# A change to a kernel

A Trainium2 kernel in Tile for eight cores. Each change is traced through the code before it is run; then its result is given, and at the end why.

## The inputs

From the reference program:

~~~python
D_MODEL = 2048
BATCH = 1
SEQ = 256
DEPTH = 2
SB_HEADS = 8
SB_HEAD_DIM = 128
SB_WIDTH = SB_HEADS * SB_HEAD_DIM
QUERY_BLOCK = 128
SSM_WIDTH = D_MODEL // 4
SSM_GROUP = 16
SSM_GROUPS = SSM_WIDTH // SSM_GROUP
SSM_STATE = 64
SCAN_CHUNK = 128
DT_MIN = 1e-3
DT_MAX = 1e-1
MEM_TOKENS = 256
MEM_HEADS = 4
MEM_HEAD_DIM = 128
MEM_WIDTH = MEM_HEADS * MEM_HEAD_DIM
N_BRANCHES = 3
IN_WIDTH = 3 * SB_WIDTH + SSM_WIDTH + MEM_WIDTH + N_BRANCHES * D_MODEL
D_FF = ((8 * D_MODEL + 3 * 256 - 1) // (3 * 256)) * 256
DN_ALPHA = (2 * DEPTH) ** 0.25
DN_BETA = (8 * DEPTH) ** -0.25
LN_EPS = 1e-5
kernel_name = "hybrid_sb_s5_mem_deepnorm"
~~~

The reference program's inputs, by name, type and shape, before any split over the cores:

~~~text
x: bfloat16 [1, 256, 2048]
mem: bfloat16 [1, 256, 2048]
w_in: bfloat16 [2, 2048, 10240]
b_in: bfloat16 [2, 10240]
sb_w_out: bfloat16 [2, 1024, 2048]
ssm_lambda_re: bfloat16 [2, 32, 64]
ssm_lambda_im: bfloat16 [2, 32, 64]
ssm_log_dt: bfloat16 [2, 32]
ssm_b_re: bfloat16 [2, 32, 64, 16]
ssm_b_im: bfloat16 [2, 32, 64, 16]
ssm_c_re: bfloat16 [2, 32, 16, 64]
ssm_c_im: bfloat16 [2, 32, 16, 64]
ssm_d: bfloat16 [2, 512]
ssm_w_glu: bfloat16 [2, 512, 1024]
ssm_w_out: bfloat16 [2, 512, 2048]
mem_w_kv: bfloat16 [2, 2048, 1024]
mem_w_out: bfloat16 [2, 512, 2048]
w_o: bfloat16 [2, 2048, 2048]
ln1_g: bfloat16 [2, 2048]
ln1_b: bfloat16 [2, 2048]
ffn_w_gate_up: bfloat16 [2, 2048, 11264]
ffn_w_down: bfloat16 [2, 5632, 2048]
ln2_g: bfloat16 [2, 2048]
ln2_b: bfloat16 [2, 2048]
~~~

## The kernel

This version passes the check below. Parts that the changes do not touch are left out, as marked.

~~~python
from contextlib import ExitStack
import concourse.bass as bass
import concourse.tile as tile
from concourse import mybir
BF = mybir.dt.bfloat16
F32 = mybir.dt.float32
I32 = mybir.dt.int32
AL = mybir.AluOpType
AF = mybir.ActivationFunctionType
X = mybir.AxisListType.X
ALL = ("core_a", "core_b", "hbm")
GROUPS = [list(range(8))]
D = 2048
ALPHA = 4.0 ** 0.25
EPS = 1e-5
FF = 5632
FFC = 704
TWO_PI = 6.2831845
INV_2PI = 0.15915494309189535
MAGIC = 12582912.0
SCALE = 128.0 ** -0.5
def input_shard_spec():
# ... lines 23 to 39 left out
def kernel(tc, ins, outs):
    nc = tc.nc
    V, S, PE, G, SP = nc.vector, nc.scalar, nc.tensor, nc.gpsimd, nc.sync
# ... lines 43 to 54 left out
    ):
        ctx = ExitStack()
        EN = mybir.EngineType
        ctx.enter_context(tc.manual_schedule(engines={EN.PE, EN.DVE, EN.Activation}))
        bulk = []
        DEPTH = 3
        def load1(dst, src):
            i = SP.dma_start(out=dst, in_=src)
            if len(bulk) >= DEPTH:
                tc.add_manual_dep(
                    i.ins, bulk[-DEPTH].ins.name,
                    mybir.DependencyInfo(mybir.DependencyClass.Sync, mybir.DependencyReason.DATA),
                    reason="few loads in flight",
                )
            bulk.append(i)
        def load(dst, src, step=None):
            n = dst.shape[1]
            step = step or n
            for k in range(0, n, step):
                load1(dst[:, k:k + step], src[:, k:k + step])
        RING = 32
        opened = []
        def exchange(dst, src, stream, **pattern):
            exchanges([(dst, src)], stream, **pattern)
        def exchanges(pairs, stream, **pattern):
            with tc.collective(replica_groups=GROUPS, shared_outs=[d for d, _ in pairs],
                               sems=2 * len(pairs) if opened else RING, stream=stream) as cc:
                opened.append(cc)
                incs = [cc.remote_dma_broadcast_einops(d, s, remote_sem=cc.sems[2 * i], local_sem=cc.sems[2 * i + 1], **pattern)
                        for i, (d, s) in enumerate(pairs)]
                for i, (d, s) in enumerate(pairs):
                    cc.wait_inc(cc.sems[2 * i + 1], nc.gpsimd.remote_dma_broadcast_local_sem_inc, acquire_for_writing=[s])
                    cc.wait_inc(cc.sems[2 * i], incs[i], acquire=[d])
        def acc(name="acc"):
            return pacc.tile([128, 512], F32, name=name, tag="acc")
        boot = wp.tile([128, 3, 4096], BF, name="boot", tag="wdn")
        memT = boot[:, 0, :].rearrange("p (r k t) -> p r k t", r=8, k=16)
        own = ap.tile([64, D], BF, name="own", tag="hbuf")
        for h in range(2):
            load1(own[h * 16:h * 16 + 16, :], ins["x"][0, bass.ds(pid * 16 + 128 * h, 16), :])
        load1(own[32:64, :], ins["mem"][0])
        ident = cp.tile([128, 128], BF, name="ident")
        G.memset(ident[:], 1.0)
        G.affine_select(out=ident[:], in_=ident[:], pattern=[[-1, 128]], compare_op=AL.is_equal,
                        fill=0.0, base=0, channel_multiplier=1)
        mth = cp.tile([128, 128], F32, name="mth")
        G.memset(mth[:], 1.0)
        G.affine_select(out=mth[:], in_=mth[:], pattern=[[-1, 128]], compare_op=AL.is_gt,
                        fill=-1.0, base=0, channel_multiplier=1)
        jvi = cp.tile([128, 42], I32, name="jvi")
        G.iota(jvi[:, 0:9], pattern=[[1, 9]], base=0, channel_multiplier=0)
        G.iota(jvi[:, 9:42], pattern=[[1, 33]], base=-1, channel_multiplier=0)
        jv = cp.tile([128, 42], F32, name="jv")
        same = cp.tile([128, 16, 8], F32, name="same")
        G.memset(same[:], 1.0 / D)
        G.affine_select(out=same[:], in_=same[:], pattern=[[-8, 16], [0, 8]], compare_op=AL.is_ge,
                        fill=0.0, base=0, channel_multiplier=1)
        G.affine_select(out=same[:], in_=same[:], pattern=[[8, 16], [0, 8]], compare_op=AL.is_ge,
                        fill=0.0, base=7, channel_multiplier=-1)
        erow = cp.tile([1, 129], F32, name="erow")
        G.memset(erow[:, 0:128], 1.0)
        G.memset(erow[:, 128:129], 4.0 * EPS)
        nhalf = cp.tile([128, 1], F32, name="nhalf")
        V.memset(nhalf[:], -0.5)
        ones = cp.tile([128, 1], F32, name="ones")
        V.memset(ones[:], 1.0)
        warm = cp.tile([128, 1], F32, name="warm")
        S.activation(warm[:], ones[:], AF.Exp)
        W = [dict(), dict()]
        def win(l):
            return ins["w_in"][l].rearrange("(k p) e -> p k e", p=128)
        def load_u(l):
            t = W[l]["u"] = wp.tile([128, 16, 64], BF, name="wu", tag="wu")
            load(t[:], win(l)[:, :, bass.ds(pid * 64 + 3072, 64)])
        def load_qkv(l, which):
            if "qkv" not in W[l]:
                W[l]["qkv"] = wp.tile([128, 3, 16, 128], BF, name="wqkv", tag="wqkv")
            for t in which:
                load(W[l]["qkv"][:, t], win(l)[:, :, bass.ds(pid * 128 + 1024 * t, 128)], 8)
        def load_kv(l):
            t = W[l]["kv"] = wp.tile([128, 16, 128], BF, name="wkv", tag="wkv")
            load(t[:], ins["mem_w_kv"][l].rearrange("(p k) e -> p k e", k=16))
        def load_qm(l):
            t = W[l]["qm"] = wp.tile([128, 16, 128], BF, name="wqm", tag="wqm")
            load(t[:], win(l)[:, :, bass.ds(head * 128 + 3584, 128)], 8)
        def load_gate(l, b):
            t = W[l][f"g{b}"] = wp.tile([128, 16, 256], BF, name=f"wg{b}", tag=f"wg{b}")
            load(t[:], win(l)[:, :, bass.ds(pid * 256 + 4096 + 2048 * b, 256)], 4)
        def load_small(l):
            w = W[l]
            blk = ap.tile([128, 40, 256], BF, name="wsmall", tag="hbuf")
            w["glu"] = blk[0:64, 0:8, :]
            glu = ins["ssm_w_glu"][l].rearrange("(r p) e -> p r e", p=64)
            load(blk[0:64, 0:8, 0:128], glu[:, :, bass.ds(head * 128, 128)])
            load(blk[0:64, 0:8, 128:256], glu[:, :, bass.ds(head * 128 + 512, 128)])
            w["sb"] = blk[:, 8:16, :]
            load(w["sb"], ins["sb_w_out"][l].rearrange("(k p) e -> p k e", p=128), 4)
            w["mem"] = blk[:, 20:24, :]
            load(w["mem"], ins["mem_w_out"][l].rearrange("(k p) e -> p k e", p=128))
            w["ssm"] = blk[:, 16:20, :]
            load(w["ssm"], ins["ssm_w_out"][l].rearrange("(k p) e -> p k e", p=128))
            w["o"] = blk[:, 24:40, :].rearrange("p (j n) e -> p j (n e)", j=2)
            for j in range(2):
                for n in range(0, D, 1024):
                    load1(w["o"][:, j, n:n + 1024], ins["w_o"][l][j * 128:j * 128 + 128, n:n + 1024])
        def load_gu(l, blocks, parts=(0, 1)):
            src = ins["ffn_w_gate_up"][l].rearrange("(k p) e -> p k e", p=128)
            for b in blocks:
                if b < 2:
                    for i in parts:
                        n = ("gate", "up")[i]
                        t = W[l][f"{n}{b}"] = wp.tile([128, 16, 256], BF, name=f"w{n}{b}", tag=("wga", "wg")[b] + str(i))
                        load(t[:], src[:, :, bass.ds(pid * FFC + FF * i + 256 * b, 256)], 4)
                else:
                    t = W[l]["gu2"] = wp.tile([128, 16, 384], BF, name="wgu2", tag="wqkv")
                    for i in range(2):
                        load(t[:, :, 192 * i:192 * i + 192], src[:, :, bass.ds(pid * FFC + FF * i + 512, 192)], 4)
        def load_down(l):
            t = W[l]["down"] = wp.tile([128, 6, D], BF, name="wdown", tag="wdn")
            src = ins["ffn_w_down"][l]
            for i in range(5):
                for n in range(0, D, 1024):
                    load1(t[:, i, n:n + 1024], src[i * 128:i * 128 + 128, n:n + 1024])
            load1(t[0:64, 5, :], src[640:704, :])
        P = [dict(), dict()]
        srow = cp.tile([4, 2 * 128 + 2], BF, name="srow")
        brow = boot[0:4, 1, :].rearrange("p (i c) -> p i c", i=2)
        cn = cp.tile([64, 2, 2, 2, 64], BF, name="cn")
        prow = boot[32:34, 1, 0:1536].rearrange("l (r p) -> l r p", r=12)
        col = cp.tile([128, 24], F32, name="col")
        lnp = cp.tile([128, 4, 2, 256], BF, name="lnp")
        LN = ("ln1_g", "ln2_g", "ln1_b", "ln2_b")
        def load_ssm_params():
            for i, n in enumerate(("ssm_lambda_re", "ssm_lambda_im")):
                S.dma_start(out=srow[:, i * 128:i * 128 + 128], in_=ins[n].rearrange("l (q g) p -> (l q) (g p)", q=2))
            S.dma_start(out=srow[:, 256:258], in_=ins["ssm_log_dt"].rearrange("l (q g) -> (l q) g", q=2))
            for i, n in enumerate(("ssm_b_re", "ssm_b_im")):
                S.dma_start(out=brow[:, i], in_=ins[n].rearrange("l (q g) p c -> (l q) (g p c)", q=2))
            for i, n in enumerate(("ssm_c_re", "ssm_c_im")):
                S.dma_start(out=cn[:, i, :, 0, :], in_=ins[n].rearrange("l g c p -> (g c) l p"))
        def load_params():
            b_in = ins["b_in"]
            SP.dma_start(out=prow[:, 0, 0:64], in_=b_in[:, bass.ds(pid * 64 + 3072, 64)])
            SP.dma_start(out=prow[:, 1:4, :], in_=b_in[:, 0:3072].rearrange("l (t p) -> l t p", t=3)[:, :, bass.ds(pid * 128, 128)])
            SP.dma_start(out=prow[:, 5:11, :].rearrange("l (b j) p -> l b (j p)", b=3),
                        in_=b_in[:, 4096:10240].rearrange("l (b p) -> l b p", b=3)[:, :, bass.ds(pid * 256, 256)])
            SP.dma_start(out=prow[:, 4, :], in_=b_in[:, bass.ds(head * 128 + 3584, 128)])
            SP.dma_start(out=prow[:, 11, 0:64], in_=ins["ssm_d"][:, :])
        def load_ln():
            for i, n in enumerate(LN):
                for l in range(2):
                    src = ins[n][l].rearrange("(c f) -> c f", c=8).unsqueeze(0).to_broadcast([16, 8, 256])
                    G.dma_start(out=lnp[:, i, l, :], in_=src)
                    P[l][n] = lnp[:, i, l]
        def load_xr():
            for h in range(2):
                xa[h] = ap.tile([128, 256], BF, name="xr", tag=f"xa{h}")
                src = ins["x"][0, bass.ds(pid * 16 + 128 * h, 16), :].rearrange("t (c f) -> (t c) f", c=8)
                G.dma_start(out=xa[h][:], in_=src)
        def prep_params():
            t = ptr.tile([128, 1024], BF, name="prt", tag="tr")
            for r in range(12):
                n = 64 if r in (0, 11) else 128
                PE.transpose(t[0:n, 2 * r:2 * r + 2], prow[:, r, 0:n], ident[32:34, 32:34])
            S.copy(col[0:64, :], t[0:64, 0:24])
            S.copy(col[64:128, 2:22], t[64:128, 2:22])
            G.tensor_scalar(col[:, 10:22], col[:, 10:22], 0.5, None, AL.mult)
            c = lambda r, l, n=128: col[0:n, 2 * r + l:2 * r + l + 1]
            for l in range(2):
                P[l].update(b_u=c(0, l, 64), b_q=c(1, l), b_k=c(2, l), b_v=c(3, l), b_qm=c(4, l), d=c(11, l, 64),
                            b_g=[[c(5 + 2 * b + j, l) for j in range(2)] for b in range(3)])
        pw = cp.tile([128, 3, 4, 9], F32, name="pw")
        cs = cp.tile([128, 2, 4, 42], F32, name="cs")
        sinS = cp.tile([128, 2, 4, 33], F32, name="sinS")
        bb = cp.tile([128, 2, 4, 16], F32, name="bb")
        mg = cp.tile([128, 4, 9], F32, name="mg")
        shared = {"pf": "mt2", "turns": "mt0", "tag": "me0", "tbg": "me1", "tav": "apt0", "tbv": "apt1",
                  "bd": "mt1"}
        f = lambda nm, shape, dt=F32: tp.tile(shape, dt, name=f"sp_{nm}", tag=shared.get(nm, f"sp_{nm}"), bufs=1)
        tables = {}
        def table_tiles(l, E):
            sw = tp.tile([128, 2, 2, 8, 64], BF, name="sw", tag="part", bufs=1)
            bd = f("bd", [128, 2, 2, 2, 64], BF)
            ck = cp.tile([128, 2, 2, 9, 64], BF, name="ck", tag="s_ck")
            decay = cp.tile([128, 2, 2, 17], F32, name="decay", tag="s_decay")
            tables[l] = sw, bd, ck, decay
            for t in (sw, ck, bd, decay):
                E.memset(t[:], 0.0)
        def prep_scalars():
            drow = f("drow", [4, 2, 64], BF)
            V.tensor_copy(drow[:], srow[:, 256:258].unsqueeze(2).to_broadcast([4, 2, 64]))
            t = ptr.tile([128, 1024], BF, name="srt", tag="tr")
# ... lines 247 to 265 left out
            def wrap(x):
                n = tp.tile([128, 4, 42], F32, name="sp_wr", tag="ath0", bufs=1)
                n = n[:, :, 0:x.shape[2]]
                V.tensor_scalar(n, x, MAGIC, None, AL.add)
                V.tensor_scalar(n, n, MAGIC, None, AL.subtract)
                V.tensor_sub(x, x, n)
# ... lines 272 to 314 left out
        def prep_tables(l):
            p = P[l]
            L = slice(2 * l, 2 * l + 2)
# ... lines 318 to 321 left out
            p["decay"] = decay
            def cplx(E, nm, dst, n, xr, xi, ar_, ai_, op):
                ta, tb = f("ta" + nm, [128, 2, 9, 16]), f("tb" + nm, [128, 2, 9, 16])
                E.tensor_tensor(ta[:, :, 0:n], xr, ar_, AL.mult)
                E.tensor_tensor(tb[:, :, 0:n], xi, ai_, AL.mult)
                for g in range(2):
                    for q in range(2):
                        c0 = (2 * q + g) * 16
                        E.tensor_tensor(dst[g * 64:g * 64 + 64, q, :, c0:c0 + 16],
                                        ta[g * 64:g * 64 + 64, q, 0:n], tb[g * 64:g * 64 + 64, q, 0:n], op)
            pk = lambda i, n: pw[:, i, L, 0:n].unsqueeze(3).to_broadcast([128, 2, n, 16])
            ex = lambda a, n: a.unsqueeze(2).to_broadcast([128, 2, n, 16])
            br_, bi_ = ex(bb[:, 0, L], 8), ex(bb[:, 1, L], 8)
            cplx(G, "g", sw[:, :, 0], 8, br_, bi_, pk(0, 8), pk(1, 8), AL.subtract)
            cplx(G, "g", sw[:, :, 1], 8, br_, bi_, pk(1, 8), pk(0, 8), AL.add)
            if l == 0:
                V.tensor_copy(cn[:, :, :, 1, :], cn[:, :, :, 0, :])
            cc_ = f("cc", [128, 2, 2, 16])
            for r in range(2):
                ct = ptr.tile([128, 1024], BF, name="ct", tag="tr")
# ... lines 342 to 346 left out
            cr_, ci_ = ex(cc_[:, 0], 9), ex(cc_[:, 1], 9)
            cplx(V, "v", ck[:, :, 0], 9, cr_, ci_, pk(0, 9), pk(1, 9), AL.subtract)
            yield
            cplx(V, "v", ck[:, :, 1], 9, cr_, ci_, pk(2, 9), pk(0, 9), AL.subtract)
# ... lines 351 to 357 left out
            wt = cp.tile([128, 16, 128], BF, name="wt", tag="s_wt")
            for hh in range(2):
                tps = ptr.tile([128, 1024], BF, name="wtp", tag="tr")
# ... lines 361 to 374 left out
            kp = cp.tile([128, 4, 64], BF, name="kp", tag="s_kp")
# ... lines 376 to 378 left out
            p["kp"] = kp
        def XT(xT, k):
            return xT[:, :, (k % 2) * 8 + k // 2, :]
        def gather_inputs():
            t = ptr.tile([128, 1024], BF, name="xt", tag="tr")
# ... lines 384 to 386 left out
            tm = ptr.tile([128, 1024], BF, name="mt", tag="tr")
            for k in range(16):
                PE.transpose(tm[:, k * 32:k * 32 + 32], own[32:64, k::16], ident[32:64, 32:64])
            xs = ap.tile([128, 2, 256], BF, name="xs", tag="kvs")
            for h, copy in enumerate((V.tensor_copy, S.copy)):
                copy(xs[:, h].rearrange("p (k t) -> p k t", k=16),
                     t[:, 0:512].rearrange("p (k h t) -> p h k t", k=16, h=2)[:, h])
            xT = boot[:, 2, :].rearrange("p (r f) -> p r f", r=8)
            ms = ap.tile([128, 512], BF, name="ms", tag="hm")
            S.copy(ms[:], tm[:, 0:512])
            exchanges([(xT, xs[:].rearrange("p h f -> p (h f)")), (memT.rearrange("p r k t -> p r (k t)"), ms[:])],
                      "x", repeat="R p f -> S p R f")
            return [xT.rearrange("p r (h k t) -> p h r k t", h=2, k=16)[:, h] for h in range(2)]
        xa = [None, None]
        class MemKV:
            def __init__(s, l):
                s.l = l
            def mm(s):
                ps = acc("kvps")
                for k in range(16):
                    PE.matmul(ps[:, 0:256], W[s.l]["kv"][:, k, :], memT[:, :, k, :], start=k == 0, stop=k == 15)
                mine = ap.tile([128, 256], BF, name="kvm", tag="lxo")
                S.copy(mine[:], ps[:, 0:256])
                s.every = ap.tile([128, 8, 256], BF, name="kva", tag=("recv", "xT0")[s.l], bufs=s.l + 1)
                exchange(s.every[:], mine[:], "kv", repeat="R p f -> S p R f")
            def sel(s):
                l = s.l
                sel = ap.tile([128, 2, 256], BF, name="kvs", tag="kvs")
                V.tensor_copy(sel[:, 0:1, :], s.every[:, bass.ds(head, 1), :])
                V.tensor_copy(sel[:, 1:2, :], s.every[:, bass.ds(head + 4, 1), :])
                km = cp.tile([128, 256], BF, name=f"km{l}")
                G.tensor_copy(km[:], sel[:, 0, :])
                vm = cp.tile([128, 2, 128], BF, name=f"vm{l}")
                t = ptr.tile([128, 1024], BF, name="vmt", tag="tr")
                for b in range(2):
                    PE.transpose(t[:, b * 128:(b + 1) * 128], sel[:, 1, b * 128:(b + 1) * 128], ident[:])
                S.copy(vm[:].rearrange("p a b -> p (a b)"), t[:, 0:256])
                P[l]["km"], P[l]["vm"] = km, vm
        class Layer:
            def __init__(s, l):
                s.l, s.w, s.p = l, W[l], P[l]
                s.kT = ap.tile([128, 256], BF, name="kT", tag="kT")
                s.vn = ap.tile([128, 2, 128], BF, name="vn", tag="vn")
                s.last = None
        class Mix:
            def __init__(s, L, h, xT):
                s.L, s.l, s.h, s.xT, s.p, s.w = L, L.l, h, xT, L.p, L.w
                s.out = ap.tile([128, 256], BF, name="mixo", tag=f"mixo{h}")
                s.gt = ap.tile([128, 3, 2, 128], BF, name="gt", tag=f"gt{h}")
            def t(s, nm, shape, dt=F32):
                return tp.tile(shape, dt, name=nm, tag=nm, bufs=1)
            def th(s, nm, shape, dt=F32):
                return tp.tile(shape, dt, name=nm, tag=f"{nm}{s.h}", bufs=1)
            def u(s):
                s.u2 = u2 = tp.tile([128, 128], BF, name="u2", tag=f"u2{s.h}", bufs=1)
                ups = acc("ups")
                for k in range(16):
                    PE.matmul(ups[0:64, 0:128], s.w["u"][:, k, :], XT(s.xT, k), start=k == 0, stop=k == 15)
                S.activation(u2[0:64, :], ups[0:64, 0:128], AF.Identity, bias=s.p["b_u"])
                S.activation(u2[64:128, 1:128], ups[0:64, 0:127], AF.Identity, bias=s.p["b_u"])
                V.memset(u2[64:128, 0:128:8], 0.0)
            def sps(s):
                u2, p, h = s.u2, s.p, s.h
                sps = acc("sps")
                for q in range(2):
                    for r in range(2):
                        for kk in range(4):
                            c0 = (r * 2 + q) * 16
                            PE.matmul(sps[:, c0:c0 + 16], p["wt"][:, (q * 2 + r) * 4 + kk, :], u2[:, 7 - 2 * kk::8],
                                      start=kk == 0, stop=kk == 3)
                rot = lambda a, i: a[:, :, 16 * h + i:16 * h + i + 16]
                cosb = lambda i: rot(p["cos"], i).unsqueeze(1).to_broadcast([128, 2, 2, 16])
                sin = lambda r, i: rot(p["sinS"][:, r], i)
                m1, m2 = s.t("ss_m1", [128, 2, 2, 17]), s.t("ss_m2", [128, 2, 2, 16])
                sx = s.t("ss_sx", [128, 2, 2, 16])
                gt = tp.tile([128, 2, 2, 17], F32, name="ss_g", tag="ss_g", bufs=2)
                S.copy(sx[:].rearrange("n r q j -> n (r q j)"), sps[:, 0:64])
                if h == 0:
                    V.memset(m1[:, :, :, 0:1], 0.0)
                else:
                    V.tensor_copy(m1[:, :, :, 0:1], s.L.last[:, :, :, 16:17])
                V.tensor_tensor(m1[:, :, :, 1:17], sx[:], cosb(1), AL.mult)
                for r in range(2):
                    V.tensor_mul(m2[:, r], sx[:, 1 - r], sin(r, 1))
                V.tensor_add(m1[:, :, :, 1:17], m1[:, :, :, 1:17], m2[:])
                fl = lambda t: t[:].rearrange("n r q j -> n (r q j)")
                V.tensor_tensor_scan(fl(gt), fl(p["decay"]), fl(m1), 0.0, AL.mult, AL.add)
                s.L.last = gt
                V.tensor_tensor(sx[:], gt[:, :, :, 0:16], cosb(0), AL.mult)
                for r in range(2):
                    V.tensor_mul(m2[:, r], gt[:, 1 - r, :, 0:16], sin(r, 0))
                s.hp = s.th("ss_hp", [128, 2, 2, 16], BF)
                V.tensor_sub(s.hp[:], sx[:], m2[:])
            def yps(s):
                u2, p, hp = s.u2, s.p, s.hp
                yps = acc("yps")
                yv = yps[0:64, 0:128].rearrange("n (j t) -> n j t", t=8)
                uv = u2[:].rearrange("n (j t) -> n j t", t=8)
                for kk in range(4):
                    k = 2 * kk
                    PE.matmul(yv[:, :, k:8], p["kp"][:, kk, :], uv[:, :, 0:8 - k], start=kk == 0, stop=False)
                for t in range(8):
                    for q in range(2):
                        for r in range(2):
                            PE.matmul(yv[:, :, t], p["ck"][:, q, r, t + 1, :], hp[:, r, q, :], start=False,
                                      stop=t == 7 and q == 1 and r == 1)
                y, th = (s.th(f"gl_{n}", [64, 128]) for n in ("y", "th"))
                y2 = s.t("gl_y2", [64, 128])
                V.scalar_tensor_tensor(y[:], u2[0:64, :], p["d"], yps[0:64, 0:128], AL.mult, AL.add)
                V.tensor_mul(y2[:], y[:], y[:])
                V.tensor_scalar(y2[:], y2[:], 0.044715, 1.0, AL.mult, AL.add)
                V.tensor_mul(y2[:], y2[:], y[:])
                S.activation(th[:], y2[:], AF.Tanh, scale=0.7978845608028654)
                s.y, s.gth = y, th
            def gelu(s):
                y, th = s.y, s.gth
                gm = ap.tile([64, 128], BF, name="gm", tag=f"gm{s.h}")
                V.scalar_tensor_tensor(gm[:], th[:], 1.0, y[:], AL.add, AL.mult)
                s.ga = ap.tile([64, 8, 128], BF, name="ga", tag=f"ga{s.h}")
                exchange(s.ga[:], gm[:], f"g{s.h}", repeat="R p f -> S p R f")
            def glu(s):
                w = s.w["glu"]
                gs = s.t("gs", [64, 8, 64], BF)
                V.tensor_copy(gs[:], s.ga[:, :, bass.ds(half * 64, 64)])
                pa, pb = acc("gpa"), acc("gpb")
                for dst, c0 in ((pb, 128), (pa, 0)):
                    for r in range(8):
                        PE.matmul(dst[:, 0:64], w[:, r, c0:c0 + 128], gs[:, r, :], start=r == 0, stop=r == 7)
                th = s.t("gth", [128, 64])
                S.activation(th[:], pb[:, 0:64], AF.Tanh, scale=0.25)
                V.scalar_tensor_tensor(s.out[:, 192:256], th[:], 1.0, pa[:, 0:64], AL.add, AL.mult)
            def send(s):
                s.all = ap.tile([128, 8, 256], BF, name="sg", tag=f"sg{s.h}")
                exchange(s.all[:], s.out[:], f"s{s.h}", repeat="R p f -> S p R f")
            def proj(s, t):
                ps = acc("qk")
                for k in range(16):
                    PE.matmul(ps[:, 0:128], s.w["qkv"][:, t, k, :], XT(s.xT, k), start=k == 0, stop=k == 15)
                return ps[:, 0:128]
            def k(s):
                S.activation(s.L.kT[:, s.h * 128:(s.h + 1) * 128], s.proj(1), AF.Identity, bias=s.p["b_k"])
            def q(s):
                s.qT = s.th("qT", [128, 128], BF)
                S.activation(s.qT[:], s.proj(0), AF.Identity, bias=s.p["b_q"])
            def v(s):
                s.vT = s.th("vT", [128, 128], BF)
                S.activation(s.vT[:], s.proj(2), AF.Identity, bias=s.p["b_v"])
            def vt(s):
                t = ptr.tile([128, 1024], BF, name="vt", tag="tr")
                PE.transpose(t[:, 0:128], s.vT[:], ident[:])
                S.copy(s.L.vn[:, s.h, :], t[:, 0:128])
            def zmm(s):
                n = 128 * (s.h + 1)
                zp = acc("zp")
                PE.matmul(zp[:, 0:n], s.qT[:], s.L.kT[:, 0:n], start=True, stop=True)
                s.a = a = s.th("ath", [128, 256])
                S.activation(a[:, 0:n], zp[:, 0:n], AF.Tanh, scale=0.5 * SCALE)
            def zd(s):
                n = 128 * (s.h + 1)
                a, pt = s.a, s.th("apt", [128, 258])
                V.tensor_tensor(a[:, n - 128:n], a[:, n - 128:n], mth[:], AL.min)
                V.tensor_scalar(a[:, 0:n], a[:, 0:n], -0.5, 0.5, AL.mult, AL.add)
                V.memset(pt[:, n:n + 1], 1.0)
                V.tensor_tensor_scan(pt[:, 0:n][:, ::-1], a[:, 0:n][:, ::-1], ones[:].to_broadcast([128, n]), 1.0,
                                     AL.mult, AL.mult)
                s.wb = tp.tile([128, 256], BF, name="awb", tag=f"awb{s.h}", bufs=1)
                V.tensor_sub(s.wb[:, 0:n], pt[:, 1:n + 1], pt[:, 0:n])
            def awt(s):
                n = 128 * (s.h + 1)
                t = ptr.tile([128, 1024], BF, name="awt", tag="tr")
                for b in range(s.h + 1):
                    PE.transpose(t[:, b * 128:(b + 1) * 128], s.wb[:, b * 128:(b + 1) * 128], ident[:])
                s.wT = tp.tile([128, 256], BF, name="awT", tag=f"awT{s.h}", bufs=1)
                S.copy(s.wT[:, 0:n], t[:, 0:n])
            def sbp(s):
                ps = acc("sbp")
                for b in range(s.h + 1):
                    PE.matmul(ps[:, 0:128], s.L.vn[:, b, :], s.wT[:, b * 128:(b + 1) * 128], start=b == 0, stop=b == s.h)
                V.tensor_copy(s.out[:, 0:128], ps[:, 0:128])
            def xs(s):
                s.xsel = s.t("xs", [128, 4, 16, 16], BF)
                V.tensor_copy(s.xsel[:], s.xT[:, bass.ds(half * 4, 4), :, :])
            def qm(s):
                ps = acc("qmp")
                for k in range(16):
                    PE.matmul(ps[:, 0:64], s.w["qm"][:, k, :], XT(s.xsel, k), start=k == 0, stop=k == 15)
                s.qmT = s.th("qm", [128, 64], BF)
                S.activation(s.qmT[:], ps[:, 0:64], AF.Identity, bias=s.p["b_qm"])
            def smp(s):
                sp = acc("smp")
                PE.matmul(sp[0:64, 0:256], s.qmT[:], s.p["km"][:], start=True, stop=True)
                s.mx = mx = tp.tile([64, 4], F32, name="mx", tag="mx")
                V.reduce_max(mx[:, 0:1], sp[0:64, 0:256], axis=X)
                V.tensor_scalar(mx[:, 1:2], mx[:, 0:1], -SCALE, None, AL.mult)
                s.e = e = s.th("me", [64, 256])
                S.activation(e[:], sp[0:64, 0:256], AF.Exp, bias=mx[:, 1:2], scale=SCALE, accum_out=mx[:, 2:3])
            def soft(s):
                mx, e = s.mx, s.e
                V.reciprocal(mx[:, 3:4], mx[:, 2:3])
                s.pb = s.th("mpb", [64, 256], BF)
                V.tensor_scalar(s.pb[:], e[:], mx[:, 3:4], None, AL.mult)
            def mpt(s):
                t = ptr.tile([128, 1024], BF, name="mpt", tag="tr")
                for b in range(2):
                    PE.transpose(t[:, b * 64:(b + 1) * 64], s.pb[:, b * 128:(b + 1) * 128], ident[0:64, 0:64])
                s.pT = s.th("mpT", [128, 2, 64], BF)
                S.copy(s.pT[:].rearrange("p b t -> p (b t)"), t[:, 0:128])
            def mmp(s):
                ps = acc("mmp")
                for b in range(2):
                    PE.matmul(ps[:, 0:64], s.p["vm"][:, b, :], s.pT[:, b, :], start=b == 0, stop=b == 1)
                V.tensor_copy(s.out[:, 128:192], ps[:, 0:64])
            def g(s, b, js=(0, 1)):
                for j in js:
                    ps = acc("gps")
                    for k in range(16):
                        PE.matmul(ps[:, 0:128], s.w[f"g{b}"][:, k, j * 128:(j + 1) * 128], XT(s.xT, k),
                                  start=k == 0, stop=k == 15)
                    S.activation(s.gt[:, b, j, :], ps[:, 0:128], AF.Tanh, scale=0.5, bias=s.p["b_g"][b][j])
            def br(s, j):
                w, all_ = s.w, s.all
                if j == 0:
                    s.mm = ap.tile([128, 2, 128], BF, name="mrg", tag=f"mrg{s.h}")
                    s.bp = [None, None]
                ps = s.bp[j] = [acc(f"br{b}") for b in range(3)]
                for b, wt, kn, rhs in (
                    (0, w["sb"], 8, lambda k: all_[:, k, 0:128]),
                    (2, w["mem"], 4, lambda k: all_[:, k::4, 128:192]),
                    (1, w["ssm"], 4, lambda k: all_[:, k::4, 192:256]),
                ):
                    for k in range(kn):
                        PE.matmul(ps[b][:, 0:128], wt[:, k, j * 128:(j + 1) * 128], rhs(k),
                                  start=k == 0, stop=k == kn - 1)
            def gated(s, j):
                ps, m = s.bp[j], [s.t(f"mt{b}", [128, 2, 128]) for b in range(3)] if j == 0 else s.bm
                s.bm = m
                for b in (0, 2, 1):
                    V.scalar_tensor_tensor(m[b][:, j], s.gt[:, b, j], 1.0, ps[b][:, 0:128], AL.add, AL.mult)
                V.tensor_add(m[0][:, j], m[0][:, j], m[2][:, j])
                V.scalar_tensor_tensor(s.mm[:, j], m[1][:, j], 0.25, m[0][:, j], AL.mult, AL.add)
            def wo(s):
                return Norm(s.L, 1, s.h).sums(
                    [lambda n, j=j: (s.mm[:, j, :], s.w["o"][:, j, n]) for j in range(2)], ((0, 1, 2), (3,)))
        class Norm:
            def __init__(s, L, which, h):
                s.L, s.l, s.n, s.h, s.p = L, L.l, which, h, L.p
                s.xo = None
            def sums(s, terms, runs):
                part = tp.tile([128, D], BF, name="part", tag="part", bufs=1)
                for run in runs:
                    ps = {n: acc("pp") for n in run}
                    for i, term in enumerate(terms):
                        for n in run:
                            a, b = term(slice(n * 512, n * 512 + 512))
                            PE.matmul(ps[n][:], a, b, start=i == 0, stop=i == len(terms) - 1)
                    for n in run:
                        (S.copy, V.tensor_copy)[n % 2](part[:, n * 512:n * 512 + 512], ps[n][:])
                s.recv = ap.tile([128, 8, 256], BF, name="recv", tag="recv")
                exchange(s.recv[:], part[:], f"p{s.h}", rearrange="R (S t) (c f) -> S (t c) R f", sizes={"c": 8})
                return s
            def reduce(s):
                h = s.h
                y = s.y = tp.tile([128, 256], F32, name="ly", tag=f"ly{h}", bufs=1)
                z = s.z = tp.tile([128, 256], F32, name="lz", tag=f"lz{h}", bufs=1)
                st = s.st = tp.tile([128, 2], F32, name="lst", tag=f"lst{h}", bufs=1)
                total = acc("tot")
                for r in range(8):
                    PE.matmul(total[:, 0:256], ident[:], s.recv[:, r, :], start=r == 0, stop=r == 7)
                V.scalar_tensor_tensor(y[:], xa[h][:], 2.0 * ALPHA, total[:, 0:256], AL.mult, AL.add, accum_out=st[:, 0:1])
                S.activation(z[:], y[:], AF.Square, accum_out=st[:, 1:2])
            def stats(s):
                h, st = s.h, s.st
                ps = acc("lps")
                PE.matmul(ps[:, 0:2], same[:].rearrange("p t c -> p (t c)"), st[:], start=True, stop=False)
                PE.matmul(ps[:, 1:2], erow[:, 0:128], erow[:, 128:129], start=False, stop=True)
                m = s.m = tp.tile([128, 4], F32, name="lm", tag=f"lm{h}", bufs=1)
                V.tensor_scalar(m[:, 0:1], ps[:, 0:1], -1.0, None, AL.mult)
                V.scalar_tensor_tensor(m[:, 1:2], m[:, 0:1], ps[:, 0:1], ps[:, 1:2], AL.mult, AL.add)
                G.tensor_tensor(m[:, 3:4], m[:, 1:2], nhalf[:], AL.pow)
            def apply(s):
                m, h, z = s.m, s.h, s.z
                if s.xo is not None:
                    return s.xo
                V.tensor_scalar(z[:], s.y[:], m[:, 0:1], m[:, 3:4], AL.add, AL.mult)
                V.tensor_mul(z[:], z[:], s.p[f"ln{s.n}_g"])
                xo = ap.tile([128, 256], BF, name="lxo", tag="lxo")
                V.tensor_add(xo[:], z[:], s.p[f"ln{s.n}_b"])
                s.xo = xo
                return xo
            def spread(s):
                xo, h = s.apply(), s.h
                t = ptr.tile([128, 1024], BF, name="lt", tag="tr")
                for j in range(2):
                    PE.transpose(t[:, j * 128:(j + 1) * 128], xo[:, j * 128:(j + 1) * 128], ident[:])
                xs = ap.tile([128, 256], BF, name="lxs", tag="lxs")
                V.tensor_copy(xs[:].rearrange("p (j c t) -> p j c t", j=2, c=8),
                              t[:, 0:256].rearrange("p (j t c) -> p j c t", j=2, t=16))
                xT = ap.tile([128, 8, 16, 16], BF, name=f"xT{h}", tag=f"xT{h}", bufs=2)
                exchange(xT[:].rearrange("p r k t -> p r (k t)"), xs[:], f"x{h}", repeat="R p f -> S p R f")
                na = ap.tile([128, 256], F32, name="xa", tag=f"xa{h}", bufs=1)
                G.tensor_tensor(na[:], s.z[:], s.p[f"ln{s.n}_b"], AL.add)
                xa[h] = na
                return xT
            def final(s):
                xo, h = s.apply(), s.h
                xf = ap.tile([128, D], BF, name=f"xf{h}", tag=f"xT{h}", bufs=2)
                exchange(xf[:], xo[:], f"x{h}", repeat="R (t c) f -> S (R t) (c f)", sizes={"c": 8})
                for n, q in enumerate((SP, S)):
                    q.dma_start(out=out[h * 128 + n * 64:h * 128 + n * 64 + 64, :], in_=xf[n * 64:n * 64 + 64, :])
        class Ffn:
            def __init__(s, L, h, xT):
                s.L, s.l, s.w, s.h, s.xT = L, L.l, L.w, h, xT
                s.hm = ap.tile([128, 6, 128], BF, name="hm", tag="hm")
            def mm(s, ps, c, w, col):
                for k in range(16):
                    PE.matmul(ps[:, c:c + 128], w[:, k, col:col + 128], XT(s.xT, k), start=k == 0, stop=k == 15)
            def silu(s, pg):
                p, n = pg.shape
                t = tp.tile([128, 256], F32, name="fth", tag="fth")
                th = t[0:p, 0:n]
                S.activation(th, pg, AF.Tanh, scale=0.5)
                V.scalar_tensor_tensor(th, th, 1.0, pg, AL.add, AL.mult)
                return th
            def gate(s, b):
                pg = acc("fg")
                for i in range(2):
                    s.mm(pg, i * 128, s.w[f"gate{b}"], i * 128)
                s.th = s.silu(pg[:, 0:256])
            def up(s, b):
                pu = acc("fu")
                for i in range(2):
                    s.mm(pu, i * 128, s.w[f"up{b}"], i * 128)
                V.tensor_mul(s.hm[:, 2 * b:2 * b + 2, :].rearrange("p a b -> p (a b)"), s.th, pu[:, 0:256])
                s.order = getattr(s, "order", []) + [2 * b, 2 * b + 1]
            def tail(s):
                w = s.w["gu2"]
                px, pyz = acc("fx"), acc("fyz")
                s.mm(px, 0, w, 0)
                s.mm(pyz, 0, w, 128)
                tx = s.silu(px[:, 0:128])
                s.mm(pyz, 128, w, 256)
                u4 = tp.tile([128, 128], F32, name="fu4", tag="fu4", bufs=1)
                u5 = tp.tile([64, 128], F32, name="fu5", tag="fu5", bufs=1)
                S.copy(u4[0:64, :], pyz[64:128, 0:128])
                S.copy(u4[64:128, :], pyz[0:64, 128:256])
                V.tensor_mul(s.hm[:, 4, :], tx, u4[:])
                S.copy(u5[:], pyz[64:128, 128:256])
                V.tensor_mul(s.hm[0:64, 5, :], s.silu(pyz[0:64, 0:128]), u5[:])
                s.order = getattr(s, "order", []) + [4, 5]
            def down(s):
                rows = lambda i: 128 if i < 5 else 64
                return Norm(s.L, 2, s.h).sums(
                    [lambda c, i=i, n=rows(i): (s.hm[0:n, i, :], s.w["down"][0:n, i, c]) for i in s.order], ((0, 1), (2, 3)))
        load_ssm_params()
        table_tiles(0, V)
        V.tensor_copy(jv[:], jvi[:])
        load_u(0)
        load_params()
        load_kv(0)
        load_qkv(0, (1, 0))
        load_gate(0, 0)
        load_qkv(0, (2,))
        load_qm(0)
        load_gate(0, 1)
        load_gate(0, 2)
        xT = gather_inputs()
# ... lines 753 to 756 left out
        for _ in sc:
            pass
        load_small(0)
        L = Layer(0)
        a, b = [Mix(L, h, xT[h]) for h in range(2)]
        a.u()
        b.u()
        pt = prep_tables(0)
        next(pt)
        next(pt)
        next(pt)
        kv = MemKV(0)
        kv.mm()
        load_xr()
        load_ln()
        load_kv(1)
        load_gu(0, (0, 2))
        a.k()
        b.k()
        a.q()
        b.q()
        for _ in pt:
            pass
        a.zmm()
        b.zmm()
        a.sps()
        a.v()
        b.sps()
        b.v()
        a.g(0, (0,))
        a.xs()
        a.yps()
        a.vt()
        a.qm()
        b.xs()
        b.vt()
        a.gelu()
        b.qm()
        b.yps()
        a.zd()
        kv.sel()
        a.g(0, (1,))
        b.gelu()
        a.awt()
        a.smp()
        b.zd()
        b.smp()
        a.sbp()
        a.soft()
        b.awt()
        b.soft()
        a.mpt()
        b.sbp()
        a.g(1, (0,))
        b.mpt()
        a.mmp()
        b.mmp()
        a.glu()
        a.send()
        a.g(1, (1,))
        b.glu()
        b.send()
        a.g(2)
        b.g(0, (0,))
        load_gu(0, (1,), (0,))
        load_down(0)
        load_gu(0, (1,), (1,))
        load_u(1)
        load_qm(1)
        a.br(0)
        a.br(1)
        a.gated(0)
        a.gated(1)
        n0 = a.wo()
        b.g(0, (1,))
        b.g(1)
        kv = MemKV(1)
        kv.mm()
        n0.reduce()
        b.g(2, (0,))
        n0.stats()
        b.g(2, (1,))
        load_gate(1, 2)
        b.br(0)
        n0.apply()
        b.br(1)
        b.gated(0)
        x0 = n0.spread()
        b.gated(1)
        n1 = b.wo()
        for l in range(2):
            if l == 0:
                load_small(1)
            A = Ffn(L, 0, x0)
            A.gate(0)
            A.up(0)
            A.tail()
            if l == 0:
                kv.sel()
            n1.reduce()
            A.gate(1)
            n1.stats()
            n1.apply()
            A.up(1)
            x1 = n1.spread()
            n0 = A.down()
            B = Ffn(L, 1, x1)
            if l == 0:
                table_tiles(1, G)
                pt = prep_tables(1)
                next(pt)
            B.tail()
            if l == 0:
                load_qkv(1, (1, 0, 2))
                next(pt)
            B.gate(1)
            if l == 0:
                next(pt)
            n0.reduce()
            B.up(1)
            n0.stats()
            if l == 0:
                load_gate(1, 0)
                load_gate(1, 1)
            n0.apply()
            B.gate(0)
            if l == 0:
                for _ in pt:
                    pass
            if l == 0:
                xT0 = n0.spread()
                load_gu(1, (0,))
            else:
                n0.final()
            B.up(0)
            n1 = B.down()
            if l == 1:
                n1.reduce()
                n1.stats()
                n1.final()
                break
            load_down(1)
            L = Layer(1)
            a = Mix(L, 0, xT0)
            a.xs()
            a.u()
            a.k()
# ... lines 904 to 973 left out
~~~

## The check

Each version is built for the chip and then run in the instruction-level simulator with its race detector on. The run must end, and the outputs must be finite and agree with the reference within bounds. A version can fail by a data race, a semaphore race, a deadlock, NaN or inf, wrong values, a read of memory that it has not written, or a refusal by the build. The simulator fills memory that was never written with NaN and refuses most reads of bytes that still belong to an earlier tile. Tile gives a tile its slot at its first write; tiles of one tag take their slots in the order in which the code first writes them, while other ready work may be reordered; a deadlock over slots is found when the kernel is built.

## Change 1, to the kernel above

~~~diff
--- before.py
+++ after.py
@@ -87,8 +87,8 @@
                     cc.wait_inc(cc.sems[2 * i], incs[i], acquire=[d])
         def acc(name="acc"):
             return pacc.tile([128, 512], F32, name=name, tag="acc")
-        boot = wp.tile([128, 3, 4096], BF, name="boot", tag="wdn")
-        memT = boot[:, 0, :].rearrange("p (r k t) -> p r k t", r=8, k=16)
+        boot = wp.tile([128, 2, 4096], BF, name="boot", tag="wdn")
+        memT = wp.tile([128, 8, 16, 32], BF, name="memT", tag="wdm")
         own = ap.tile([64, D], BF, name="own", tag="hbuf")
         for h in range(2):
             load1(own[h * 16:h * 16 + 16, :], ins["x"][0, bass.ds(pid * 16 + 128 * h, 16), :])
@@ -170,12 +170,13 @@
                     for i in range(2):
                         load(t[:, :, 192 * i:192 * i + 192], src[:, :, bass.ds(pid * FFC + FF * i + 512, 192)], 4)
         def load_down(l):
-            t = W[l]["down"] = wp.tile([128, 6, D], BF, name="wdown", tag="wdn")
+            first = wp.tile([128, 4, D], BF, name="wdown", tag="wdn")
+            last = wp.tile([128, 2, D], BF, name="wdownb", tag="wdm")
+            t = W[l]["down"] = [(first, i, 128) for i in range(4)] + [(last, 0, 128), (last, 1, 64)]
             src = ins["ffn_w_down"][l]
-            for i in range(5):
-                for n in range(0, D, 1024):
-                    load1(t[:, i, n:n + 1024], src[i * 128:i * 128 + 128, n:n + 1024])
-            load1(t[0:64, 5, :], src[640:704, :])
+            for i, (w, j, n) in enumerate(t):
+                for c in range(0, D, 1024):
+                    load1(w[0:n, j, c:c + 1024], src[i * 128:i * 128 + n, c:c + 1024])
         P = [dict(), dict()]
         srow = cp.tile([4, 2 * 128 + 2], BF, name="srow")
         brow = boot[0:4, 1, :].rearrange("p (i c) -> p i c", i=2)
@@ -332,8 +333,8 @@
             pk = lambda i, n: pw[:, i, L, 0:n].unsqueeze(3).to_broadcast([128, 2, n, 16])
             ex = lambda a, n: a.unsqueeze(2).to_broadcast([128, 2, n, 16])
             br_, bi_ = ex(bb[:, 0, L], 8), ex(bb[:, 1, L], 8)
-            cplx(G, "g", sw[:, :, 0], 8, br_, bi_, pk(0, 8), pk(1, 8), AL.subtract)
-            cplx(G, "g", sw[:, :, 1], 8, br_, bi_, pk(1, 8), pk(0, 8), AL.add)
+            cplx((G, V)[l], "gv"[l], sw[:, :, 0], 8, br_, bi_, pk(0, 8), pk(1, 8), AL.subtract)
+            cplx((G, V)[l], "gv"[l], sw[:, :, 1], 8, br_, bi_, pk(1, 8), pk(0, 8), AL.add)
             if l == 0:
                 V.tensor_copy(cn[:, :, :, 1, :], cn[:, :, :, 0, :])
             cc_ = f("cc", [128, 2, 2, 16])
@@ -391,10 +392,10 @@
             for h, copy in enumerate((V.tensor_copy, S.copy)):
                 copy(xs[:, h].rearrange("p (k t) -> p k t", k=16),
                      t[:, 0:512].rearrange("p (k h t) -> p h k t", k=16, h=2)[:, h])
-            xT = boot[:, 2, :].rearrange("p (r f) -> p r f", r=8)
-            ms = ap.tile([128, 512], BF, name="ms", tag="hm")
+            xT = boot[:, 0, :].rearrange("p (r f) -> p r f", r=8)
+            ms = ap.tile([128, 512], BF, name="ms", tag="hm0")
             S.copy(ms[:], tm[:, 0:512])
-            exchanges([(xT, xs[:].rearrange("p h f -> p (h f)")), (memT.rearrange("p r k t -> p r (k t)"), ms[:])],
+            exchanges([(xT, xs[:].rearrange("p h f -> p (h f)")), (memT[:].rearrange("p r k t -> p r (k t)"), ms[:])],
                       "x", repeat="R p f -> S p R f")
             return [xT.rearrange("p r (h k t) -> p h r k t", h=2, k=16)[:, h] for h in range(2)]
         xa = [None, None]
@@ -414,9 +415,9 @@
                 sel = ap.tile([128, 2, 256], BF, name="kvs", tag="kvs")
                 V.tensor_copy(sel[:, 0:1, :], s.every[:, bass.ds(head, 1), :])
                 V.tensor_copy(sel[:, 1:2, :], s.every[:, bass.ds(head + 4, 1), :])
-                km = cp.tile([128, 256], BF, name=f"km{l}")
+                km = cp.tile([128, 256], BF, name=f"km{l}", tag="km")
                 G.tensor_copy(km[:], sel[:, 0, :])
-                vm = cp.tile([128, 2, 128], BF, name=f"vm{l}")
+                vm = cp.tile([128, 2, 128], BF, name=f"vm{l}", tag="vm")
                 t = ptr.tile([128, 1024], BF, name="vmt", tag="tr")
                 for b in range(2):
                     PE.transpose(t[:, b * 128:(b + 1) * 128], sel[:, 1, b * 128:(b + 1) * 128], ident[:])
@@ -631,7 +632,7 @@
             def __init__(s, L, which, h):
                 s.L, s.l, s.n, s.h, s.p = L, L.l, which, h, L.p
                 s.xo = None
-            def sums(s, terms, runs):
+            def sums(s, terms, runs, between=()):
                 part = tp.tile([128, D], BF, name="part", tag="part", bufs=1)
                 for run in runs:
                     ps = {n: acc("pp") for n in run}
@@ -641,6 +642,8 @@
                             PE.matmul(ps[n][:], a, b, start=i == 0, stop=i == len(terms) - 1)
                     for n in run:
                         (S.copy, V.tensor_copy)[n % 2](part[:, n * 512:n * 512 + 512], ps[n][:])
+                    for stage in between if run is runs[0] else ():
+                        stage()
                 s.recv = ap.tile([128, 8, 256], BF, name="recv", tag="recv")
                 exchange(s.recv[:], part[:], f"p{s.h}", rearrange="R (S t) (c f) -> S (t c) R f", sizes={"c": 8})
                 return s
@@ -696,7 +699,7 @@
         class Ffn:
             def __init__(s, L, h, xT):
                 s.L, s.l, s.w, s.h, s.xT = L, L.l, L.w, h, xT
-                s.hm = ap.tile([128, 6, 128], BF, name="hm", tag="hm")
+                s.hm = ap.tile([128, 6, 128], BF, name="hm", tag=f"hm{h}")
             def mm(s, ps, c, w, col):
                 for k in range(16):
                     PE.matmul(ps[:, c:c + 128], w[:, k, col:col + 128], XT(s.xT, k), start=k == 0, stop=k == 15)
@@ -725,18 +728,19 @@
                 s.mm(pyz, 0, w, 128)
                 tx = s.silu(px[:, 0:128])
                 s.mm(pyz, 128, w, 256)
-                u4 = tp.tile([128, 128], F32, name="fu4", tag="fu4", bufs=1)
-                u5 = tp.tile([64, 128], F32, name="fu5", tag="fu5", bufs=1)
+                u4 = tp.tile([128, 128], F32, name="fu4", tag="mt0", bufs=1)
+                u5 = tp.tile([64, 128], F32, name="fu5", tag="mt1", bufs=1)
                 S.copy(u4[0:64, :], pyz[64:128, 0:128])
                 S.copy(u4[64:128, :], pyz[0:64, 128:256])
                 V.tensor_mul(s.hm[:, 4, :], tx, u4[:])
                 S.copy(u5[:], pyz[64:128, 128:256])
                 V.tensor_mul(s.hm[0:64, 5, :], s.silu(pyz[0:64, 0:128]), u5[:])
                 s.order = getattr(s, "order", []) + [4, 5]
-            def down(s):
-                rows = lambda i: 128 if i < 5 else 64
-                return Norm(s.L, 2, s.h).sums(
-                    [lambda c, i=i, n=rows(i): (s.hm[0:n, i, :], s.w["down"][0:n, i, c]) for i in s.order], ((0, 1), (2, 3)))
+            def down(s, between=()):
+                def term(i):
+                    w, j, n = s.w["down"][i]
+                    return lambda c: (s.hm[0:n, i, :], w[0:n, j, c])
+                return Norm(s.L, 2, s.h).sums([term(i) for i in s.order], ((0, 1), (2, 3)), between)
         load_ssm_params()
         table_tiles(0, V)
         V.tensor_copy(jv[:], jvi[:])
@@ -767,9 +771,6 @@
         next(pt)
         kv = MemKV(0)
         kv.mm()
-        load_xr()
-        load_ln()
-        load_kv(1)
         load_gu(0, (0, 2))
         a.k()
         b.k()
@@ -780,117 +781,128 @@
         a.zmm()
         b.zmm()
         a.sps()
+        a.g(0, (0,))
+        b.sps()
+        a.g(0, (1,))
+        a.xs()
+        b.xs()
+        b.g(0)
+        a.yps()
         a.v()
-        b.sps()
+        a.zd()
+        b.yps()
         b.v()
-        a.g(0, (0,))
-        a.xs()
-        a.yps()
+        a.gelu()
+        b.zd()
+        b.gelu()
+        load_xr()
+        load_ln()
         a.vt()
         a.qm()
-        b.xs()
         b.vt()
-        a.gelu()
         b.qm()
-        b.yps()
-        a.zd()
         kv.sel()
-        a.g(0, (1,))
-        b.gelu()
         a.awt()
         a.smp()
-        b.zd()
+        b.awt()
         b.smp()
+        a.g(1, (0,))
         a.sbp()
+        b.sbp()
         a.soft()
-        b.awt()
         b.soft()
+        a.g(1, (1,))
         a.mpt()
-        b.sbp()
-        a.g(1, (0,))
         b.mpt()
+        b.g(1, (0,))
         a.mmp()
         b.mmp()
         a.glu()
         a.send()
-        a.g(1, (1,))
+        b.g(1, (1,))
         b.glu()
         b.send()
-        a.g(2)
-        b.g(0, (0,))
-        load_gu(0, (1,), (0,))
+        load_gu(0, (1,))
+        load_kv(1)
         load_down(0)
-        load_gu(0, (1,), (1,))
         load_u(1)
         load_qm(1)
+        a.g(2)
+        b.g(2, (0,))
+        load_gate(1, 2)
         a.br(0)
         a.br(1)
         a.gated(0)
         a.gated(1)
+        b.g(2, (1,))
         n0 = a.wo()
-        b.g(0, (1,))
-        b.g(1)
-        kv = MemKV(1)
-        kv.mm()
-        n0.reduce()
-        b.g(2, (0,))
-        n0.stats()
-        b.g(2, (1,))
-        load_gate(1, 2)
         b.br(0)
-        n0.apply()
         b.br(1)
         b.gated(0)
-        x0 = n0.spread()
         b.gated(1)
         n1 = b.wo()
+        load_small(1)
+        n0.reduce()
+        n0.stats()
+        n0.apply()
+        x0 = n0.spread()
+        table_tiles(1, V)
+        n1.reduce()
+        n1.stats()
+        n1.apply()
+        x1 = n1.spread()
+        pt = prep_tables(1)
         for l in range(2):
+            A, B = Ffn(L, 0, x0), None
+            A.gate(0)
             if l == 0:
-                load_small(1)
-            A = Ffn(L, 0, x0)
-            A.gate(0)
+                next(pt)
             A.up(0)
             A.tail()
             if l == 0:
-                kv.sel()
-            n1.reduce()
+                next(pt)
+            else:
+                n1.reduce()
             A.gate(1)
-            n1.stats()
-            n1.apply()
+            if l == 0:
+                next(pt)
+            else:
+                n1.stats()
+                n1.apply()
             A.up(1)
-            x1 = n1.spread()
-            n0 = A.down()
+            if l == 0:
+                kv = MemKV(1)
+                kv.mm()
+            else:
+                x1 = n1.spread()
             B = Ffn(L, 1, x1)
             if l == 0:
-                table_tiles(1, G)
-                pt = prep_tables(1)
-                next(pt)
+                B.gate(0)
+                B.up(0)
+                for _ in pt:
+                    pass
+            n0 = A.down()
+            if l == 1:
+                B.gate(0)
+                B.up(0)
             B.tail()
             if l == 0:
                 load_qkv(1, (1, 0, 2))
-                next(pt)
             B.gate(1)
+            n0.reduce()
             if l == 0:
-                next(pt)
-            n0.reduce()
+                load_gate(1, 0)
             B.up(1)
             n0.stats()
+            n0.apply()
             if l == 0:
-                load_gate(1, 0)
                 load_gate(1, 1)
-            n0.apply()
-            B.gate(0)
-            if l == 0:
-                for _ in pt:
-                    pass
-            if l == 0:
-                xT0 = n0.spread()
                 load_gu(1, (0,))
+                out0 = []
+                n1 = B.down([kv.sel, lambda: out0.append(n0.spread())])
+                xT0 = out0[0]
             else:
-                n0.final()
-            B.up(0)
-            n1 = B.down()
-            if l == 1:
+                n1 = B.down([n0.final])
                 n1.reduce()
                 n1.stats()
                 n1.final()
~~~

### Trace

1. Hunks in order.
- `boot` shrinks to two 8 KiB planes, tag `wdn`. `memT` becomes its own tile, tag `wdm`.
- `load_down` splits into `wdown` [128,4,D] (`wdn`) and `wdownb` [128,2,D] (`wdm`).
- `prep_tables`: the `sw` products move to V for layer 1, with scratch names `tav`/`tbv`.
- `gather_inputs`: `xT` is plane 0 of `boot`; `ms` takes tag `hm0`.
- `km` and `vm` get tags shared by both layers.
- `sums` gains `between`, run after the first run's copies.
- `hm` takes tag `hm{h}`.
- `fu4` takes tag `mt0` and `fu5` takes tag `mt1`, each with bufs=1.
- `down` takes terms from the list and passes `between`.
- The schedule is reordered: `load_down(0)` before `a.g(2)`; `table_tiles(1, V)` and `prep_tables(1)` around the start of the l == 0 FFN; `MemKV(1).mm` after `A.up(1)`.

2. Sizes of the split. `boot` is 2·4096·2 = 16384 bytes and `wdown` is 4·2048·2 = 16384. `memT` is 8·16·32·2 = 8192 and `wdownb` is 2·2048·2 = 8192. The sum is 24576, the old 3·4096·2. `brow` (partitions 0:4) and `prow` (32:34) stay in plane 1 and `xT` takes plane 0, so no bytes overlap.

3. Down indices. `t` lists (first,0..3,128), (last,0,128), (last,1,64). Trip i = 0 loads rows 0:128, i = 3 rows 384:512, and i = 5 rows 640:704 into `w[0:64, 1]`. `term(5)` reads `hm[0:64,5]` with `w[0:64,1,c]`. The old mapping is preserved.

4. Can the loads stall in a circle? Each `load1` waits for the one three back. `wdownb` needs `memT` released, and its last reader is `MemKV(1).mm`, placed after `A.up(1)`. Before that point PE needs gate0, up0, gu2, gate1, up1 and kv(1). All are issued ahead: `load_gu(0, (0, 2))`, then `load_gu(0, (1,))`, `load_kv(1)`, and only then `load_down(0)`. Loads behind it (`load_u(1)`, `load_qm(1)`, `load_gate(1, 2)`, `load_small(1)`) serve layer 1. `A.down`, the first user of `wdownb`, follows `kv.mm()`. `wdown` needs `boot` released by `b.g(2, (1,))`, which needs gate(0,2), loaded early. No circle here.

5. Does `recv` deadlock now that `b.wo()` precedes `n0.reduce()`? If `recv` has one slot, the second exchange waits for `n0.reduce`'s matmuls. The exchange is issued by Pool, while PE in `b.wo` writes only `acc` tiles and the copies write only `part`. PE therefore goes on to `n0.reduce`, which frees `recv`. That arrangement is live.

6. Tag `part`: `sw(1)` is memset by `table_tiles(1, V)` after `n0.spread()`, when the previous holder is `b.wo`'s `part`, freed once its exchange has sent. The next holder is `A.down`'s `part`, written after `for _ in pt: pass`, which exhausts the generator. The order of uses fits the single slot.

7. The new tag of `fu5` raises the same question. Holders of `mt1` with bufs=1, in first-write order, include `bd(0)` (`shared` has `"bd": "mt1"`), then `m[1]` of `a.gated` and of `b.gated`, and then `bd(1)`, memset in `table_tiles(1, V)`:
`for t in (sw, ck, bd, decay): E.memset(t[:], 0.0)`.
The next holder is `u5` in the first `A.tail()`:
`S.copy(u5[:], pyz[64:128, 128:256])`.
That write needs `bd(1)` released, meaning all its accessors done.

8. When is `bd(1)` last accessed? The trip l = 0 runs `A.gate(0)`, `next(pt)` (first), `A.up(0)`, `A.tail()`, `next(pt)` (second), `A.gate(1)`, `next(pt)` (third), and the remainder after `B.up(0)`. The first `next` stops no later than the printed `yield` just after `cplx(V, "v", ck[:, :, 0], ...)`. The second half, `ck[:, :, 1]`, is written only after that yield.

The lines that use `bd` lie among those left out (318 to 321, 342 to 346, 351 to 357, 361 to 374, 376 to 378), so their text cannot be quoted. The shapes do bound its role. `bd` is [128,2,2,2,64]: state by q, r, two lags, 64 channels, zeroed to be block diagonal. `kp` is [128,4,64], read in `yps` with `u2`, whose upper 64 rows are the input delayed by one step. A product of a 128-column operand (2·64) with `ck[:, q, r, k]` of 64 columns, summed over q and r, has the shape of one [128,64] slice of `kp`. This sum needs both halves r of `ck`, so the read of `bd` would fall after the first yield. `kp` itself is allocated near the end of the generator, after `wt`. No printed line before the first yield reads `bd`. This is an inference from shapes, but a strong one.

9. Follow the order. ACT, DVE and PE are under `tc.manual_schedule`, so their instructions keep code order. In `A.tail()`, ACT's copy into `u5` waits for the release of `bd(1)`. DVE's `V.tensor_mul(s.hm[0:64, 5, :], ..., u5[:])` follows that copy, and `cplx(V, "v", ck[:, :, 1], ...)` stands behind this multiply on DVE. The reads of `bd` need that `ck` half. The copy thus waits for `bd`, `bd` waits for `ck[:, :, 1]`, `ck` waits for the multiply, and the multiply waits for the copy: a cycle.

A second slot could break it, but `f` and `fu5` both say `bufs=1`. Reordering could break it too, but the engines concerned are manually ordered. In the old code `fu5` had its own tag, and `table_tiles(1, G)` came after `A.down()`, so the old code had no such cycle.

10. Does `fu4` in `mt0` share the fault? `mt0` holds "turns", whose visible naming places it in the scalar preparation, and then `m[0]` of `gated`. All of these come before `A.tail()`, and the layer-1 tables do not memset it.

11. Remaining places, briefly.
- `tav` and `tbv` use `apt0`/`apt1`, whose layer-0 users `a.zd` and `b.zd` are long past.
- `km` for layer 1 is written in `kv.sel`, inside `B.down`, after layer 0's `smp`; its readers come later.
- `out0.append(n0.spread())` runs inside `B.down` before `xT0 = out0[0]`.
- `ms` in `hm0` is released by the first exchange before A's `hm`.
- `every(1)` shares `xT0` (bufs=2) with `x0`, and a third tile arrives only after `A.up(1)` has read `x0`.

12. Weighing. The one fault found is the slot cycle between `bd(1)` and `u5` over `mt1`. It follows from fixed program order rather than from timing, and it would be found when slots are allocated at build. The only doubt is the unprinted position of the last `bd` read: only a use wholly inside the first stage would escape. The forecast is a deadlock.

Verdict before the run: it deadlocks (chance of passing: 9 in 100).

### Result

The version deadlocked.

~~~text
concourse.bass_interp.DeadlockException: Deadlock detected!
Tile recv_1374 (needed by I-1376, InstRemoteDMABroadcastHostgenTriggerAnt from kernel.py::80) is waiting for a slot of tag 'recv' (without tag= or offset=, a tile's tag is its name) of pool 'act' (bufs=1); all of that tag's slots are held by kva_506.
Tile xs_747 (needed by I-748, InstTensorCopy from kernel.py::569) is waiting for a slot of tag 'xs' (without tag= or offset=, a tile's tag is its name) of pool 'tmp' (bufs=1); all of that tag's slots are held by xs_745.
Tile wup1_1202 (needed by I-1203, InstDMACopy from kernel.py::62) is waiting for a slot of tag 'wg1' of pool 'wts' (bufs=1); all of that tag's slots are held by wg1_201.
If the tiles on a line above must be live at the same time, raise bufs= for their tag or give some of them another tag.
Core 0, ins I-825, InstTensorScalarPtr from kernel.py::496 deadlocked waiting for instruction I-748, InstTensorCopy from kernel.py::569 to start in instruction I-825
Core 0, ins I-826, InstTensorTensor from kernel.py::497 deadlocked waiting for instruction I-825, InstTensorScalarPtr from kernel.py::496 to complete in instruction I-826
Core 0, ins I-827, InstTensorScalarPtr from kernel.py::498 deadlocked waiting for instruction I-826, InstTensorTensor from kernel.py::497 to complete in instruction I-827
Core 0, ins I-828, InstTensorTensor from kernel.py::499 deadlocked waiting for instruction I-827, InstTensorScalarPtr from kernel.py::498 to complete in instruction I-828
Core 0, ins I-828, InstTensorTensor from kernel.py::499 deadlocked waiting for instruction I-825, InstTensorScalarPtr from kernel.py::496 to complete in instruction I-828
Core 0, ins I-829, InstActivation from kernel.py::500 deadlocked waiting for instruction I-828, InstTensorTensor from kernel.py::499 to complete in instruction I-829
Core 0, ins I-848, InstActivation from kernel.py::534 deadlocked waiting for instruction I-829, InstActivation from kernel.py::500 to start in instruction I-848
[cut]
~~~

## Trying a fix

Tile xs_747 waits for the single slot of 'xs', held by xs_745: I-748 (line 569) is b.xs's copy, now directly after a.xs. Freeing the slot takes a.qm's matmuls, which PE reaches after a.vt. That transposes a.v's vT, written by I-848 (line 534); ACT holds it behind a.yps's tanh I-829 (line 500), which awaits I-828, I-827, I-826 and I-825, queued on DVE behind I-748. The early b.xs() closes this circle; the log is cut afterwards. b.xs must follow a.qm; a second slot would cost space. The same slip, hidden here, is step 9's u5 on bd(1)'s single 'mt1' slot, where the last use of bd likely comes after A.tail. u5 can follow u4 in 'mt0': u4's only reader precedes u5's write in the code.

~~~diff
--- before.py
+++ after.py
@@ -730,5 +730,5 @@
                 s.mm(pyz, 128, w, 256)
                 u4 = tp.tile([128, 128], F32, name="fu4", tag="mt0", bufs=1)
-                u5 = tp.tile([64, 128], F32, name="fu5", tag="mt1", bufs=1)
+                u5 = tp.tile([64, 128], F32, name="fu5", tag="mt0", bufs=1)
                 S.copy(u4[0:64, :], pyz[64:128, 0:128])
                 S.copy(u4[64:128, :], pyz[0:64, 128:256])
@@ -786,5 +786,4 @@
         a.g(0, (1,))
         a.xs()
-        b.xs()
         b.g(0)
         a.yps()
@@ -800,4 +799,5 @@
         a.vt()
         a.qm()
+        b.xs()
         b.vt()
         b.qm()
~~~

With b.xs after a.qm, DVE has already issued all that a.v and a.vt need, so the 'xs' slot comes free. The u5 copy then waits only for the earlier multiply that reads u4, and bd(1) stays undisturbed. No tag grows and no tile is added, so the space total holds. The risk is another circle that the first hid: the early load_down(0), 'part' shared with sw, or left-out lines of the generator and of layer 1. Chance of passing: 77 in 100.

The patched version passed the check.

The pass confirms that these edits together clear the deadlock; the patched version was not run on a chip. Moving `b.xs()` cures the `xs` circle and gives up the two adjacent copies. The `u5` hunk rests on a guess at left-out uses of `bd`, and no run tested it alone. It gives up `mt1` for `fu5`, and ACT's copy into `u5` now waits for the multiply that reads `u4`.

## Why change 1 failed

The deciding rule is one slot per tag, taken in code order on manually ordered engines: the previous holder's last reader must not depend on work queued behind the next holder's first write. It comes from `bufs=1` in `s.t`, the `tc.manual_schedule` line and the stated slot rule. Before the change `b.xs()` stood after `a.qm()`, the only reader of a's `xsel`, so the slot always came free.

On a chip. The build stops while the instructions are being ordered, so no program exists and nothing reaches a chip.

The trace in hindsight. Reached the outcome by a wrong cause: the trace blamed `mt1`, while the message names waits on `recv`, `xs` and `wg1`, and the one that its listed instructions lead back to is on `xs`, earlier in the program than `A.tail()`. The miss is an omission: step 1's list of reordered calls and step 11's remaining places never test `a.xs()` with `b.xs()`.

Steps 7 to 9 argued for a cycle between `bd` and `u5`. Step 8 rested on left-out lines for the last `bd` read. The message does not list `u5` as waiting, so it neither confirms nor refutes that cycle, and no run moved `b.xs()` alone. The patched version avoids it by putting `u5` in `mt0`, so its pass does not settle the question. The `recv` wait in the message is not the one step 5 weighed: its holder is the tile that `kv.sel()` reads, and not the `recv` that `n0.reduce()` reads.

To carry over. When calls are reordered under manually ordered engines, check for each tag that the last use of the tile whose slot the next tile takes (with one slot, the previous tile) can run without that next tile's first write or anything queued behind it.
